# A change to a kernel

A Trainium2 kernel in Tile for eight cores. Each change is traced through the code before it is run; then its result is given, and at the end why.

## The inputs

From the reference program:

~~~python
D_MODEL = 1024
BATCH = 1
SEQ = 256
DEPTH = 2
GROUP_HEADS = 4
HEAD_DIM = 64
GROUP_WIDTH = GROUP_HEADS * HEAD_DIM
N_GROUPS = 4
D_MIX = N_GROUPS * GROUP_WIDTH
BLOCK = 128
RET_CHUNK = 128
MLA_Q_RANK = 256
MLA_KV_RANK = 128
MLA_NOPE = 64
MLA_ROPE = 32
MLA_V = 64
ROPE_BASE = 10000.0
FORGET_BIAS_INIT = 4.0
PEER_HEADS = 8
PEER_KEYS = 128
PEER_EXPERTS = PEER_KEYS * PEER_KEYS
PEER_HALF = 128
PEER_QDIM = 2 * PEER_HALF
PEER_TOPK = 16
PEER_CHUNK = 128
EPS = 1e-6
IN_SPLITS = (GROUP_WIDTH,) * 4 + (GROUP_WIDTH,) * 3 + (GROUP_HEADS,) + (GROUP_WIDTH,) * 3 + (MLA_Q_RANK, MLA_KV_RANK, MLA_ROPE)
D_IN = sum(IN_SPLITS)
kernel_name = 'hybrid_ret_fox_sb_mla_peer'
_drawn_inputs = setup_float32
def setup_float32(seed: int = 0) -> dict:
    key = jax.random.key(0)
    ks = jax.random.split(key, 16)
    f32 = jnp.float32
    def normal(k, shape, scale):
        return jax.random.normal(k, shape, f32) * scale
    def gain(k, shape):
        return 1.0 + 0.02 * jax.random.normal(k, shape, f32)
    return {
        'x': normal(ks[0], (BATCH, SEQ, D_MODEL), 1.0),
        'norm_mix': gain(ks[1], (DEPTH, D_MODEL)),
        'w_in': normal(ks[2], (DEPTH, D_MODEL, D_IN), D_MODEL ** -0.5),
        'b_forget': FORGET_BIAS_INIT + 0.5 * jax.random.normal(ks[3], (DEPTH, GROUP_HEADS), f32),
        'norm_cq': gain(ks[4], (DEPTH, MLA_Q_RANK)),
        'norm_ckv': gain(ks[5], (DEPTH, MLA_KV_RANK)),
        'w_uq': normal(ks[6], (DEPTH, MLA_Q_RANK, GROUP_HEADS * (MLA_NOPE + MLA_ROPE)), MLA_Q_RANK ** -0.5),
        'w_ukv': normal(ks[7], (DEPTH, MLA_KV_RANK, GROUP_HEADS * (MLA_NOPE + MLA_V)), MLA_KV_RANK ** -0.5),
        'head_gain': gain(ks[8], (DEPTH, D_MIX)),
        'w_out': normal(ks[9], (DEPTH, D_MIX, D_MODEL), D_MIX ** -0.5),
        'norm_ffn': gain(ks[10], (DEPTH, D_MODEL)),
        'w_query': normal(ks[11], (DEPTH, D_MODEL, PEER_HEADS * PEER_QDIM), D_MODEL ** -0.5),
        'sub_keys': normal(ks[12], (DEPTH, PEER_HEADS, 2, PEER_KEYS, PEER_HALF), PEER_HALF ** -0.5),
        'expert_u': normal(ks[13], (DEPTH, PEER_EXPERTS, D_MODEL), D_MODEL ** -0.5),
        'expert_v': normal(ks[14], (DEPTH, PEER_EXPERTS, D_MODEL), PEER_HEADS ** -0.5),
        'norm_final': gain(ks[15], (D_MODEL,)),
    }
def setup_float32(seed=0):
    import zlib
    import numpy as np
    out = dict(_drawn_inputs(seed))
    spreads = {}
    factors = {'norm_cq': 3.09, 'norm_final': 2.886}
    for name, (base, spread) in spreads.items():
        noise = np.random.default_rng([zlib.crc32(name.encode()), seed]).standard_normal(out[name].shape)
        drawn = base * np.exp(spread * noise) if base else spread * noise
        out[name] = __import__('jax').numpy.asarray(drawn.astype(out[name].dtype))
    for name, factor in factors.items():
        out[name] = (out[name] * factor).astype(out[name].dtype)
    return out
def setup_inputs():
    return {k: jnp.asarray(v).astype(jnp.bfloat16) for k, v in setup_float32(0).items()}
~~~

## The kernel

This version passes the check below. Parts that the changes do not touch are left out, as marked.

~~~python
import numpy as np
import ml_dtypes
import concourse.bass as bass
from concourse import mybir
from concourse.kernels.custom_comms.mesh import tile_mesh_allgather_device, tile_mesh_alltoall_device
BF = mybir.dt.bfloat16
F32 = mybir.dt.float32
F16 = mybir.dt.float16
I32 = mybir.dt.int32
ACT = mybir.ActivationFunctionType
OP = mybir.AluOpType
AX = mybir.AxisListType
RG = [list(range(8))]
# ... lines 14 to 16 left out
BIG = -1e30
NC_ = 54
RQ, RK, RV, RGT, FQ, FK, FV, FF, SQ, SK, SV, CQ, CKV, KR = (
# ... lines 20 to 58 left out
        st = np.where(rel > 0, 0.0, BIG).astype(f32).reshape(2, 128, 128).transpose(1, 0, 2).reshape(128, 256)
# ... lines 60 to 65 left out
    ident = np.eye(128, dtype=f32)
    kp = np.arange(128)
    uneg = np.where(kp[:, None] >= kp[None, :], -1.0, 0.0).astype(f32)
    kd = np.zeros((128, 256), f32)
    kd[64:128] = r32
    code = (63 - np.arange(NC_)).astype(f32)
# ... lines 72 to 85 left out
def kernel(tc, ins, outs):
    nc = tc.nc
    V, S, G, T, SY = nc.vector, nc.scalar, nc.gpsimd, nc.tensor, nc.sync
# ... lines 89 to 93 left out
    pid = nc.partition_id()
    hd = pid // 2
# ... lines 96 to 103 left out
        tc.manual_schedule(engines={E.PE, E.Activation, E.DVE, E.SP}),
    ):
        def ps(shape, dt=F32):
            return pp.tile(shape, dt, tag="ps", name="ps")
        def f1(name):
            return kp.tile([128, 256], F32, name=name, tag="f1", bufs=6)
# ... lines 110 to 112 left out
        vr = cp.tile([22, 128], BF, name="vr")
# ... lines 114 to 117 left out
        ident, fold_a, fold_d, iota = cb[:, 0:128], cb[:, 128:256], cb[:, 256:384], cb[:, 384:512]
        uneg_b = cb[:, 512:640]
        code1, code2 = cb[:, 640:640 + NC_], cb[:, 640 + NC_:640 + 2 * NC_]
        bfg = cp.tile([1, 2], BF, name="bfg")
        pf = cp.tile([128, 512], F32, name="pf")
        decay, ropeQ, ropeQD = pf[:, 0:256], pf[:, 256:384], pf[:, 384:512]
        cf = cp.tile([128, 512], F32, name="cf")
        ropeK, ropeKD = cf[:, 0:256], cf[:, 256:512]
# ... lines 126 to 146 stand in the diff
            t["kBC"] = wp.tile([128, 8, 128], BF, name="kBC")
            t["cD"] = wp.tile([128, 8, 416], BF, name="cD")
            t["v"] = wp.tile([128, 8, 256], BF, name="vw")
            t["qA"] = wp.tile([128, 8, 128], BF, name="qA")
            t["qBC"] = wp.tile([128, 8, 128], BF, name="qBC")
            t["misc"] = wp.tile([128, 8, 128], BF, name="miscw")
            t["ff"] = wp.tile([128, 8, 4], BF, name="ffw")
            t["uq"] = wp.tile([128, 2, 128], BF, name="uqw")
            t["ukv"] = wp.tile([128, 128], BF, name="ukvw")
            return t
        def win_loads(l, t):
            w = ins["w_in"][l].rearrange("(k p) c -> p k c", p=128)
            def col(dst, base):
                return lambda: slow(SY.dma_start(dst, w[:, :, bass.ds(hd * 64 + base, 64)]))
            def misc():
                SY.dma_start(t["ff"][:], w[:, :, FF:FF + 4])
            def up():
                SY.dma_start(t["uq"][:, :, 0:96], ins["w_uq"][l].rearrange("(c p) f -> p c f", p=128))
                SY.dma_start(t["ukv"][:], ins["w_ukv"][l])
            return [lambda: SY.dma_start(t["cD"][:, 0:4, :], w[:, 0:4, CQ:CQ + 416]),
# ... lines 167 to 174 stand in the diff
            eng.tensor_copy(t["misc"][:, :, 64:96], t["cD"][:, :, 384:416])
            eng.tensor_copy(t["misc"][:, :, 96:112], t["cD"][:, :, 400:416])
            eng.tensor_copy(t["misc"][:, :, 112:128], t["cD"][:, :, 384:400])
            eng.tensor_copy(t["misc"][:, :, 0:1], t["ff"][:, :, bass.ds(hd, 1)])
        def rot_up(t, eng):
            eng.tensor_copy(t["uq"][:, :, 96:112], t["uq"][:, :, 80:96])
            eng.tensor_copy(t["uq"][:, :, 112:128], t["uq"][:, :, 64:80])
        def rot_qk(t, eng):
            for n in ("kA", "qA"):
                eng.tensor_copy(t[n][:, :, 64:96], t[n][:, :, 32:64])
                eng.tensor_copy(t[n][:, :, 96:128], t[n][:, :, 0:32])
        def load_wout(l):
            wo = wp.tile([128, 2, 4, 128], BF, name="wo")
# ... lines 188 to 191 left out
        def load_wq(l):
            wq = wp.tile([128, 8, 256], BF, name="wq")
# ... lines 194 to 198 left out
        def make_keyT(ky):
# ... lines 200 to 202 left out
            keyT = wp.tile([128, 256], F32, name="keyT", bufs=2)
            V.tensor_copy(keyT[:], kt_ps[:])
            return keyT
        chain = {"n": 0, "last": []}
        def slow(d):
            n = chain["n"]
            if n and len(chain["last"]) >= n:
                tc.add_manual_dep(d.ins, chain["last"][-n], mybir.DependencyInfo(
# ... lines 211 to 213 left out
        class Experts:
# ... lines 215 to 218 left out
            def u_dma(self, n):
                for m in range(self.nd, min(16, self.nd + n)):
                    self.un[m] = sp.tile([128, 1024], BF, name="un")
                    slow(SY.dma_start(self.un[m][:], ins["expert_u"][self.l, m * 128:m * 128 + 128, :]))
                self.nd = min(16, self.nd + n)
            def u_tr(self, n, engines="AV"):
                for m in range(self.nt, min(16, self.nt + n)):
                    tp = ps([128, 1024], BF)
# ... lines 227 to 233 stand in the diff
                self.nt = min(16, self.nt + n)
            def step(self, n, engines="AV"):
                for _ in range(n):
                    self.u_tr(1, engines)
                    self.u_dma(1)
            def v_dma(self, n):
                if self.v is None:
                    self.v = wp.tile([128, 16, 1024], BF, name="vexp")
                for m in range(self.nv, min(16, self.nv + n)):
                    slow(SY.dma_start(self.v[:, m, :], ins["expert_v"][self.l, m * 128:m * 128 + 128, :]))
                self.nv = min(16, self.nv + n)
        w = alloc_win()
# ... lines 246 to 257 stand in the diff
        ones_f = cp.tile([128, 128], F32, name="ones_f")
        V.memset(ones_f[:], 1.0)
        neg1_f = cp.tile([128, 128], F32, name="neg1_f")
        V.memset(neg1_f[:], -1.0)
        epst = cp.tile([128, 1], F32, name="epst")
        V.memset(epst[:], EPS)
        bfs = cp.tile([1, 2], F32, name="bfs")
        zcol = cp.tile([128, 4], F32, name="zcol")
# ... lines 266 to 268 left out
        ident_f = cp.tile([128, 128], F32, name="ident_f")
        V.tensor_copy(ident_f[:], ident)
        uneg = cp.tile([128, 128], F32, name="uneg")
        V.tensor_copy(uneg[:], uneg_b)
        iota_i = cp.tile([128, 128, 8], F16, name="iota_i")
        ix = cp.tile([128, 256], I32, name="ix")
        vec = cp.tile([128, 22], F32, name="vec")
        def rsq(out, ss, n, bias):
            S.activation(out, ss, ACT.Ln, bias=bias, scale=1.0 / n)
# ... lines 278 to 298 stand in the diff
            rsq(r[:], ss[:], 1024, epst[:])
            xq = kp.tile([128, 8, 128], F16, name="xq", tag="b2", bufs=4)
            V.tensor_copy(xq[:], X[:, :, bass.ds(own * 128, 128)])
            def projT(wt, rhs, n):
                p = ps([128, n])
                for k in range(8):
                    T.matmul(p[:], wt[:, k, :], rhs[:, k, :], start=(k == 0), stop=(k == 7))
                return p
# ... lines 307 to 319 left out
            ckv = kp.tile([128, 256], F16, name="ckv")
            V.tensor_tensor(ckv[:], p_ckv[:], rrep[:], OP.mult)
            sq = kp.tile([128, 256], F16, name="sq_kv")
            V.tensor_tensor(sq[:], ckv[:], ckv[:], OP.mult)
            cq = kp.tile([128, 2, 128], F16, name="cq")
# ... lines 325 to 330 left out
            T.matmul(p_s[:], ones_b[:], sq[:], start=True, stop=True)
            rkv = f1("rkv")
            rsq(rkv[:], p_s[:], 128, epst[:])
            p_sq = ps([128, 128])
            for c in range(2):
                T.matmul(p_sq[:], ones_b[:], sqq[:, c, :], start=(c == 0), stop=(c == 1))
# ... lines 337 to 342 stand in the diff
            G.tensor_tensor(krs[64:128, :], rrep[64:128, :], ropeKD[64:128, :], OP.mult)
            ropeKr = f1("ropeKr")
            G.tensor_tensor(ropeKr[:], ropeK, rrep[:], OP.mult)
            ropeQr = kp.tile([128, 128], F32, name="ropeQr")
            G.tensor_tensor(ropeQr[:], ropeQ, rqrep, OP.mult)
            kBC = kp.tile([128, 256], F16, name="kBCa")
# ... lines 349 to 357 stand in the diff
                for k in range(8):
# ... lines 359 to 439 stand in the diff
                    T.transpose(tp[:, b, :], e[:, b * 128:b * 128 + 128], ident_h[:])
# ... lines 441 to 479 stand in the diff
            S.activation(y[:, 0, :], O_a[:], ACT.Copy, scale=st[:, 4:5])
            yp = ps([128, 2, 128], F16)
# ... lines 482 to 491 left out
            tile_mesh_allgather_device(tc, yall[:], ysnd[:], "R p f -> S p R f", replica_groups=RG)
            bg(2)
            p = ps([128, 2, 128])
            n = 0
            for c in range(2):
                for h in range(4):
# ... lines 498 to 507 stand in the diff
            for b in range(2):
# ... lines 509 to 526 stand in the diff
            for b in range(2):
                for hf in range(2):
                    T.matmul(sc[:, b, hf, :], qT[:, hf, b * 128:b * 128 + 128], keyT[:, hf * 128:hf * 128 + 128], start=True, stop=True)
            act = kp.tile([128, 16, 256], F16, name="act")
            def mm1(m):
                p = ps([128, 2, 256])
                for i in range(2):
                    for k in range(8):
                        T.matmul(p[:, i, :], uT[:, m + i, k, :], hn[:, k, :], start=(k == 0), stop=(k == 7))
                return p
            def gelu(m, p):
                S.activation(act[:, m:m + 2, :], p[:], ACT.Gelu)
# ... lines 539 to 541 left out
            tidx = kp.tile([128, 2, 2, 16], I32, name="tidx")
            tif = kp.tile([128, 2, 2, 16], F32, name="tif")
            cs = kp.tile([128, 2, NC_], F32, name="cs")
# ... lines 545 to 547 left out
            gx = kp.tile([128, 2, NC_], F32, name="gx")
# ... lines 549 to 556 left out
            def rects(eng, dst, src, b):
                o = 0
                for (a0, a1, nb) in RECTS:
                    na = a1 - a0
                    eng.tensor_tensor(
                        dst[:, b, o:o + na * nb].rearrange("p (a c) -> p a c", a=na),
# ... lines 563 to 585 stand in the diff
            def third_level(b):
                tau = best[:, b, 15:16]
                V.scalar_tensor_tensor(kk[:, b, 0, :], cs[:, b, :], tau, ke[:, b, :], OP.is_ge, OP.mult)
                V.scalar_tensor_tensor(gx[:, b, :], gx[:, b, :], 0.5, code1, OP.mult, OP.add)
                V.scalar_tensor_tensor(kk[:, b, 1, :], cs[:, b, :], tau, gx[:, b, :], OP.is_ge, OP.mult)
# ... lines 591 to 607 left out
            gr = [None, None]
            def select(b):
                p = ps([128, 3, 16])
                lv = lall[b][:].rearrange("p h (k c) -> p (h k) c", c=3)
                for q in range(3):
                    T.matmul(p[:, q, :], lv[:, :, q], sel, start=True, stop=True)
# ... lines 614 to 638 stand in the diff
                    a = act[:, m:m + 4, b * 128:b * 128 + 128].rearrange("p i (r t) -> p i r t", r=8)
                    V.tensor_tensor(a, a, gv[:, m:m + 4], OP.mult)
            orc = [None, None]
            osum = [None, None]
            def mm2(b, between=None):
                osn = kp.tile([128, 1024], F16, name="osn", tag="b2", bufs=4)
                po = [ps([128, 512]) for _ in range(2)]
                for hf in range(2):
# ... lines 647 to 650 left out
                    else:
                        S.activation(osn[:, 512:768], po[1][:, 0:256], ACT.Copy)
                        if between is not None:
                            between()
                        V.tensor_copy(osn[:, 768:1024], po[1][:, 256:512])
                orc[b] = kp.tile([128, 8, 128], F16, name="orc", tag="b2", bufs=4)
                tile_mesh_alltoall_device(tc, orc[b][:], osn[:].rearrange("p (s d) -> p s d", s=8), replica_groups=RG)
            def reduce_x(b):
                p = ps([128, 128])
# ... lines 660 to 693 stand in the diff
        ss0 = kp.tile([128, 2], F32, name="ss0")
        junk = kp.tile([128, 1024], BF, name="junk", tag="b2", bufs=4)
        for b in range(2):
            S.activation(junk[:], x_nat[:, b, :], ACT.Square, accum_out=ss0[:, b:b + 1])
        tps = []
        for k2_ in range(0, 8, 4):
            tp = ps([128, 4, 256], BF)
            tps.append(tp)
        for b in range(2):
            for k in range(8):
                T.transpose(tps[k // 4][:, k % 4, b * 128:b * 128 + 128], x_nat[:, b, k * 128:k * 128 + 128], ident)
        vrp = ps([128, 8], BF)
        T.transpose(vrp[:], vr[0:8, :], ident[0:8, 0:8])
        V.tensor_copy(vec[:, 0:8], vrp[:])
# ... lines 708 to 727 stand in the diff
                    T.transpose(tp[:, b * 128:b * 128 + 128], x_own[:, b, :], ident)
                V.tensor_copy(xres[:], tp[:])
# ... lines 730 to 744 stand in the diff
                nxt["w"] = alloc_win()
                for f in win_loads(1, nxt["w"]):
                    f()
                nxt["wo"] = load_wout(1)
                nxt["wq"], nxt["ky"] = load_wq(1)
                nxt["ex"] = Experts(1)
                nxt["ex"].u_dma(5)
            elif n == 3:
                rot_misc(nxt["w"], V)
                rot_up(nxt["w"], V)
# ... lines 755 to 799 stand in the diff
~~~

## The check

Each version is built for the chip and then run in the instruction-level simulator with its race detector on. The run must end, and the outputs must be finite and agree with the reference within bounds. A version can fail by a data race, a semaphore race, a deadlock, NaN or inf, wrong values, a read of memory that it has not written, or a refusal by the build. The simulator fills memory that was never written with NaN and refuses most reads of bytes that still belong to an earlier tile. Tile gives a tile its slot at its first write; tiles of one tag take their slots in the order in which the code first writes them, while other ready work may be reordered; a deadlock over slots is found when the kernel is built.

## Change 1, to the kernel above

~~~diff
--- before.py
+++ after.py
@@ -126,21 +126,23 @@
         pb = cp.tile([128, 528], BF, name="pb")
         maskb, strictT, sel = pb[:, 0:256], pb[:, 256:512], pb[:, 512:528]
         x_own = cp.tile([128, 2, 128], BF, name="x_own")
-        def load_rows():
-            SY.dma_start(vr[12:16, :], ins["norm_cq"].rearrange("l (c p) -> (l c) p", p=128))
-            SY.dma_start(vr[16:18, :], ins["norm_ckv"][:, :])
-            SY.dma_start(bfg[:], ins["b_forget"].rearrange("l a -> a l"))
-            SY.dma_start(vr[8:9, :], ins["norm_mix"][1:2, bass.ds(pid * 128, 128)])
-            SY.dma_start(vr[9:11, :], ins["norm_ffn"][:, :])
-            SY.dma_start(vr[11:12, :], ins["norm_final"].rearrange("(a p) -> a p", a=1))
-            for l in range(2):
-                for c in range(2):
-                    SY.dma_start(vr[18 + 2 * l + c:19 + 2 * l + c, :].rearrange("a (e d) -> a e d", e=2),
-                                 ins["head_gain"][l:l + 1, :].rearrange("a (e f) -> a e f", e=4)[:, 2 * c:2 * c + 2, bass.ds(hd * 64, 64)])
+        rows = [lambda: SY.dma_start(vr[12:16, :], ins["norm_cq"].rearrange("l (c p) -> (l c) p", p=128)),
+                lambda: SY.dma_start(vr[16:18, :], ins["norm_ckv"][:, :]),
+                lambda: SY.dma_start(bfg[:], ins["b_forget"].rearrange("l a -> a l")),
+                lambda: SY.dma_start(vr[8:9, :], ins["norm_mix"][1:2, bass.ds(pid * 128, 128)]),
+                lambda: SY.dma_start(vr[9:11, :], ins["norm_ffn"][:, :]),
+                lambda: SY.dma_start(vr[11:12, :], ins["norm_final"].rearrange("(a p) -> a p", a=1))]
+        def gain_row(l, c):
+            return lambda: SY.dma_start(vr[18 + 2 * l + c:19 + 2 * l + c, :].rearrange("a (e d) -> a e d", e=2),
+                                        ins["head_gain"][l:l + 1, :].rearrange("a (e f) -> a e f", e=4)[:, 2 * c:2 * c + 2, bass.ds(hd * 64, 64)])
+        rows += [gain_row(l, c) for l in range(2) for c in range(2)]
         def load_tables():
             SY.dma_start(cf[:], d_cf[:, :])
+            rows.pop(0)()
             SY.dma_start(pf[:], d_pf[bass.ds(pid, 1), :, :].rearrange("a p f -> (a p) f"))
+            rows.pop(0)()
             SY.dma_start(pb[:], d_pb[bass.ds(pid, 1), :, :].rearrange("a p f -> (a p) f"))
+            rows.pop(0)()
         def alloc_win():
             t = {}
             t["kA"] = wp.tile([128, 8, 128], BF, name="kA")
@@ -167,8 +169,8 @@
                     lambda: SY.dma_start(t["cD"][:, 4:8, :], w[:, 4:8, CQ:CQ + 416]), misc,
                     col(t["kBC"][:, :, 0:64], FK), col(t["kBC"][:, :, 64:128], SK),
                     col(t["qBC"][:, :, 0:64], FQ), col(t["qBC"][:, :, 64:128], SQ),
-                    col(t["v"][:, :, 0:64], RV), col(t["v"][:, :, 64:128], FV), col(t["v"][:, :, 128:192], SV), up,
-                    col(t["kA"][:, :, 0:64], RK), col(t["qA"][:, :, 0:64], RQ),
+                    col(t["kA"][:, :, 0:64], RK), col(t["qA"][:, :, 0:64], RQ), up,
+                    col(t["v"][:, :, 0:64], RV), col(t["v"][:, :, 64:128], FV), col(t["v"][:, :, 128:192], SV),
                     col(t["v"][:, :, 192:256], RGT)]
         def rot_misc(t, eng):
             eng.memset(t["misc"][:, :, 0:64], 0.0)
@@ -227,7 +229,9 @@
                     for k in range(8):
                         T.transpose(tp[:, k * 128:k * 128 + 128], self.un[m][:, k * 128:k * 128 + 128], ident)
                     dst = self.uT[:, m].rearrange("p k e -> p (k e)")
-                    if engines[m % len(engines)] == "V":
+                    if engines[m % len(engines)] == "P":
+                        G.tensor_copy(dst, tp[:])
+                    elif engines[m % len(engines)] == "V":
                         V.tensor_copy(dst, tp[:])
                     else:
                         S.activation(dst, tp[:], ACT.Copy)
@@ -246,12 +250,15 @@
         lw = win_loads(0, w)
         for f in lw[0:3]:
             f()
-        load_rows()
         for f in lw[3:7]:
             f()
+            if rows:
+                rows.pop(0)()
         load_tables()
         for f in lw[7:]:
             f()
+            if rows:
+                rows.pop(0)()
         SY.dma_start(x_own[:], xsrc[:, :, bass.ds(pid * 128, 128)])
         ones_b = cp.tile([128, 128], BF, name="ones_b")
         V.memset(ones_b[:], 1.0)
@@ -278,21 +285,24 @@
             S.activation(out, out, ACT.Exp, scale=-0.5)
         def ln_exp_tables():
             S.preload_act_table_set("natural_log_exp_and_others")
-        def send_x(xres, gcol):
-            snd = kp.tile([128, 260], F16, name="snd", bufs=2)
-            rcv = kp.tile([128, 8, 260], F16, name="rcv", tag="rcv", bufs=2)
+        def send_x(xres, gcol, between=None):
+            snd = kp.tile([128, 256], F16, name="snd", bufs=2)
+            rcv = kp.tile([128, 8, 256], F16, name="rcv", tag="rcv", bufs=2)
             sq = f1("sqx")
+            V.tensor_scalar(snd[:], xres[:], vec[:, gcol:gcol + 1], None, OP.mult)
             S.activation(sq[:], xres[:], ACT.Square)
-            V.tensor_scalar(snd[:, 0:256], xres[:], vec[:, gcol:gcol + 1], None, OP.mult)
+            tile_mesh_allgather_device(tc, rcv[:], snd[:], "R p f -> S p R f", replica_groups=RG)
             p = ps([128, 2])
             for b in range(2):
                 T.matmul(p[:, b:b + 1], sq[:, b * 128:b * 128 + 128], ones_f[:, 0:1], start=True, stop=True)
-            V.tensor_copy(snd[:, 256:260].bitcast(F32), p[:])
-            tile_mesh_allgather_device(tc, rcv[:].bitcast(I32), snd[:].bitcast(I32), "R p f -> S p R f", replica_groups=RG)
-            return rcv
-        def sumsq(rcv):
+            s2 = kp.tile([128, 2], F32, name="s2", bufs=2)
+            r2 = kp.tile([128, 8, 2], F32, name="r2", bufs=2)
+            V.tensor_copy(s2[:], p[:])
+            tile_mesh_allgather_device(tc, r2[:].bitcast(I32), s2[:].bitcast(I32), "R p f -> S p R f", replica_groups=RG)
+            return rcv, r2
+        def sumsq(r2):
             ss = kp.tile([128, 2], F32, name="ssx", bufs=2)
-            V.tensor_reduce(ss[:], rcv[:, :, 256:260].bitcast(F32).rearrange("p r b -> p b r"), AX.X, OP.add)
+            V.tensor_reduce(ss[:], r2[:].rearrange("p r b -> p b r"), AX.X, OP.add)
             return ss
         def phase_a(l, X, ss, w, wo, xres, bg):
             r = kp.tile([128, 2], F32, name="rA")
@@ -337,6 +347,7 @@
             rcq = kp.tile([128, 128], F32, name="rcq")
             rsq(rcq[:], p_sq[:], 256, epst[:])
             p_qbc = projT(w["qBC"], xq, 128)
+            bg(3)
             ff = kp.tile([1, 3, 256], F32, name="ffrow", tag="ffrow")
             V.tensor_tensor(ff[:, 0, :], p_misc[0:1, :], rrep[0:1, :], OP.mult)
             krs = f1("krs")
@@ -349,9 +360,33 @@
             V.tensor_tensor(kBC[:], p_kbc[:], rrep[:], OP.mult)
             qBC = kp.tile([128, 128], F16, name="qBCa")
             V.scalar_tensor_tensor(qBC[:], p_qbc[:], 0.125, rqrep, OP.mult, OP.mult)
+            p_ka = projT(w["kA"], X, 256)
+            zc = ps([128, 2, 128])
+            T.matmul(zc[:].rearrange("p a b -> p (a b)"), ident, strictT, start=True, stop=False, skip_group_check=True)
+            for b in range(2):
+                T.matmul(zc[:, b, :], kBC[64:128, b * 128:b * 128 + 128], qBC[64:128, :], start=False, stop=False, skip_group_check=True)
+            zf = zc[:].rearrange("p a b -> p (a b)")
+            p_qa = projT(w["qA"], xq, 128)
             S.activation(ff[:, 1, :], ff[:, 0, :], ACT.Abs, bias=bfs[:, l:l + 1])
+            ab = f1("c_ab")
+            S.activation(ab[:], zf, ACT.Abs)
             S.activation(ff[:, 1, :], ff[:, 1, :], ACT.Exp, scale=-1.0)
+            S.activation(ab[:], ab[:], ACT.Exp, scale=-1.0)
+            S.activation(ab[:], ab[:], ACT.Ln, bias=1.0)
             S.activation(ff[:, 1, :], ff[:, 1, :], ACT.Ln, bias=1.0)
+            kD = kp.tile([128, 256], F16, name="kD")
+            ckvn = kp.tile([128, 256], F16, name="ckvn")
+            cqn = kp.tile([128, 2, 128], F16, name="cqn")
+            for c in range(2):
+                V.scalar_tensor_tensor(cqn[:, c, :], cq[:, c, :], vec[:, 12 + 2 * l + c:13 + 2 * l + c], rcq[:], OP.mult, OP.mult)
+            V.scalar_tensor_tensor(ckvn[:], ckv[:], vec[:, 16 + l:17 + l], rkv[:], OP.mult, OP.mult)
+            p_uq = ps([128, 128])
+            for c in range(2):
+                T.matmul(p_uq[:], w["uq"][:, c, :], cqn[:, c, :], start=(c == 0), stop=(c == 1))
+            p_kn = ps([64, 256])
+            T.matmul(p_kn[:], w["ukv"][:, 0:64], ckvn[:], start=True, stop=True)
+            qAp = kp.tile([128, 128], F16, name="qAp")
+            V.tensor_tensor(qAp[:], p_qa[:], ropeQr[:], OP.mult)
             vv = kp.tile([128, 2, 192], F16, name="vv")
             def value(b):
                 p = ps([128, 192])
@@ -359,81 +394,59 @@
                     T.matmul(p[:], X[:, k, b * 128:b * 128 + 128], w["v"][:, k, 0:192], start=(k == 0), stop=(k == 7))
                 return p
             pv = [value(0)]
-            zc = ps([128, 2, 128])
-            T.matmul(zc[:].rearrange("p a b -> p (a b)"), ident, strictT, start=True, stop=False, skip_group_check=True)
-            for b in range(2):
-                T.matmul(zc[:, b, :], kBC[64:128, b * 128:b * 128 + 128], qBC[64:128, :], start=False, stop=False, skip_group_check=True)
-            zf = zc[:].rearrange("p a b -> p (a b)")
-            pv.append(value(1))
-            ab = f1("c_ab")
-            S.activation(ab[:], zf, ACT.Abs)
-            S.activation(ab[:], ab[:], ACT.Exp, scale=-1.0)
-            S.activation(ab[:], ab[:], ACT.Ln, bias=1.0)
-            kD = kp.tile([128, 256], F16, name="kD")
-            ckvn = kp.tile([128, 256], F16, name="ckvn")
-            V.scalar_tensor_tensor(ckvn[:], ckv[:], vec[:, 16 + l:17 + l], rkv[:], OP.mult, OP.mult)
-            cqn = kp.tile([128, 2, 128], F16, name="cqn")
-            for c in range(2):
-                V.scalar_tensor_tensor(cqn[:, c, :], cq[:, c, :], vec[:, 12 + 2 * l + c:13 + 2 * l + c], rcq[:], OP.mult, OP.mult)
+            qDp = kp.tile([128, 128], F16, name="qDp")
+            V.scalar_tensor_tensor(qDp[:], p_uq[:], 96.0 ** -0.5, ropeQD, OP.mult, OP.mult)
+            spl = f1("c_sp")
+            V.scalar_tensor_tensor(spl[:], zf, 0.0, ab[:], OP.max, OP.add)
             V.tensor_scalar(ff[:, 2, :], ff[:, 0, :], bfs[:, l:l + 1], 0.0, OP.add, OP.min)
             V.tensor_tensor_scan(ff[:, 0, :], ff[:, 1, :], ff[:, 2, :], 0.0, OP.add, OP.subtract)
-            p_uq = ps([128, 128])
-            for c in range(2):
-                T.matmul(p_uq[:], w["uq"][:, c, :], cqn[:, c, :], start=(c == 0), stop=(c == 1))
-            p_kn = ps([64, 256])
-            T.matmul(p_kn[:], w["ukv"][:, 0:64], ckvn[:], start=True, stop=True)
-            spl = f1("c_sp")
-            V.scalar_tensor_tensor(spl[:], zf, 0.0, ab[:], OP.max, OP.add)
-            qDp = kp.tile([128, 128], F16, name="qDp")
-            V.scalar_tensor_tensor(qDp[:], p_uq[:], 96.0 ** -0.5, ropeQD, OP.mult, OP.mult)
+            S.activation(kD[0:64, :], p_kn[:], ACT.Copy)
             V.tensor_tensor(kD[64:128, :], p_misc[64:128, :], krs[64:128, :], OP.mult)
-            S.activation(kD[0:64, :], p_kn[:], ACT.Copy)
-            p_ka = projT(w["kA"], X, 256)
-            T.matmul(zc[:, 1, :], uneg[:], spl[:, 128:256], start=False, stop=False, skip_group_check=True)
-            T.matmul(zc[:, 0, :], neg1_f[:], spl[:, 128:256], start=False, stop=False, skip_group_check=True)
-            T.matmul(zc[:, 0, :], uneg[:], spl[:, 0:128], start=False, stop=True, skip_group_check=True)
             p_fd = ps([128, 128])
             T.matmul(p_fd[:], fold_d, qDp[:], start=True, stop=True)
             qD = kp.tile([128, 128], F16, name="qDa")
             S.activation(qD[:], p_fd[:], ACT.Copy)
+            p_fa = ps([128, 128])
+            T.matmul(p_fa[:], fold_a, qAp[:], start=True, stop=True)
+            qA = kp.tile([128, 128], F16, name="qAa")
+            S.activation(qA[:], p_fa[:], ACT.Copy)
+            kA = kp.tile([128, 256], F16, name="kAa")
+            V.tensor_tensor(kA[:], p_ka[:], ropeKr[:], OP.mult)
+            T.matmul(zc[:, 1, :], uneg[:], spl[:, 128:256], start=False, stop=False, skip_group_check=True)
+            T.matmul(zc[:, 0, :], neg1_f[:], spl[:, 128:256], start=False, stop=False, skip_group_check=True)
+            T.matmul(zc[:, 0, :], uneg[:], spl[:, 0:128], start=False, stop=True, skip_group_check=True)
+            sd = ps([128, 256])
+            T.matmul(sd[:], ident, maskb, start=True, stop=False)
+            T.matmul(sd[:], qD[:], kD[:], start=False, stop=True)
             sb = ps([128, 256])
             T.matmul(sb[:], ident, maskb, start=True, stop=False)
             T.matmul(sb[:], qBC[0:64, :], kBC[0:64, :], start=False, stop=False)
             T.matmul(sb[:], ones_f[0:1, :], ff[:, 0, :], start=False, stop=True)
-            for b in range(2):
-                S.activation(vv[:, b, :], pv[b][:], ACT.Copy, scale=r[:, b:b + 1])
-            p_qa = projT(w["qA"], xq, 128)
-            sd = ps([128, 256])
-            T.matmul(sd[:], ident, maskb, start=True, stop=False)
-            T.matmul(sd[:], qD[:], kD[:], start=False, stop=True)
             st = kp.tile([128, 20], F32, name="st")
             wc = kp.tile([128, 256], F16, name="c_w")
             S.activation(wc[:], zf, ACT.Exp)
+            V.tensor_reduce(st[:, 2:3], sd[:], AX.X, OP.max, negate=True)
             V.tensor_reduce(st[:, 1:2], sb[:], AX.X, OP.max, negate=True)
+            sa = ps([128, 2, 128])
+            for b in range(2):
+                T.matmul(sa[:, b, :], kA[:, b * 128:b * 128 + 128], qA[:], start=True, stop=True)
+            pv.append(value(1))
+            eD = kp.tile([128, 256], F16, name="sm_e", bufs=2)
+            S.activation(eD[:], sd[:], ACT.Exp, bias=st[:, 2:3], accum_out=zcol[:, 3:4])
             eB = kp.tile([128, 256], F16, name="sm_e", bufs=2)
             S.activation(eB[:], sb[:], ACT.Exp, bias=st[:, 1:2], accum_out=zcol[:, 1:2])
-            kA = kp.tile([128, 256], F16, name="kAa")
-            qAp = kp.tile([128, 128], F16, name="qAp")
-            V.tensor_tensor(qAp[:], p_qa[:], ropeQr[:], OP.mult)
-            V.tensor_reduce(st[:, 2:3], sd[:], AX.X, OP.max, negate=True)
-            eD = kp.tile([128, 256], F16, name="sm_e", bufs=2)
-            S.activation(eD[:], sd[:], ACT.Exp, bias=st[:, 2:3], accum_out=zcol[:, 3:4])
-            V.tensor_tensor(kA[:], p_ka[:], ropeKr[:], OP.mult)
-            p_fa = ps([128, 128])
-            T.matmul(p_fa[:], fold_a, qAp[:], start=True, stop=True)
+            wa = kp.tile([128, 256], F16, name="a_w")
+            V.tensor_tensor(wa[:], sa[:].rearrange("p a b -> p (a b)"), decay, OP.mult)
             p_g = ps([128, 64])
             for k in range(8):
                 T.matmul(p_g[:], xq[:, k, :], w["v"][:, k, 192:256], start=(k == 0), stop=(k == 7))
             p_vd = ps([128, 2, 64])
             for b in range(2):
                 T.matmul(p_vd[:, b, :], ckvn[:, b * 128:b * 128 + 128], w["ukv"][:, 64:128], start=True, stop=True)
-            qA = kp.tile([128, 128], F16, name="qAa")
-            S.activation(qA[:], p_fa[:], ACT.Copy)
+            S.activation(vv[:, 0, :], pv[0][:], ACT.Copy, scale=r[:, 0:1])
+            V.tensor_scalar(vv[:, 1, :], pv[1][:], r[:, 1:2], None, OP.mult)
             vD = kp.tile([128, 2, 64], F16, name="vD")
             S.activation(vD[:], p_vd[:], ACT.Copy)
-            O = ps([128, 4, 64])
-            for b in range(2):
-                T.matmul(O[:, 2, :], wc[:, b * 128:b * 128 + 128], vv[:, b, 128:192], start=(b == 0), stop=(b == 1))
             def tr_e(e):
                 tp = ps([128, 2, 128], F16)
                 for b in range(2):
@@ -441,39 +454,37 @@
                 eT = kp.tile([128, 2, 128], F16, name="sm_eT", bufs=2)
                 V.tensor_copy(eT[:], tp[:])
                 return eT
+            eDT = tr_e(eD)
+            O = ps([128, 4, 64])
+            for b in range(2):
+                T.matmul(O[:, 0, :], wa[:, b * 128:b * 128 + 128], vv[:, b, 0:64], start=(b == 0), stop=(b == 1))
             eBT = tr_e(eB)
             for b in range(2):
-                T.matmul(O[:, 1, :], eBT[:, b, :], vv[:, b, 64:128], start=(b == 0), stop=(b == 1))
-            eDT = tr_e(eD)
-            sa = ps([128, 2, 128])
-            for b in range(2):
-                T.matmul(sa[:, b, :], kA[:, b * 128:b * 128 + 128], qA[:], start=True, stop=True)
-            for b in range(2):
-                T.matmul(O[:, 3, :], eDT[:, b, :], vD[:, b, :], start=(b == 0), stop=(b == 1))
-            wa = kp.tile([128, 256], F16, name="a_w")
-            V.tensor_tensor(wa[:], sa[:].rearrange("p a b -> p (a b)"), decay, OP.mult)
+                T.matmul(O[:, 2, :], wc[:, b * 128:b * 128 + 128], vv[:, b, 128:192], start=(b == 0), stop=(b == 1))
             g = kp.tile([128, 4, 64], F32, name="gate", tag="f1", bufs=6)
             V.tensor_scalar(g[:, 0, :], p_g[:], rq[:], None, OP.mult)
             V.tensor_scalar(g[:, 1, :], g[:, 0, :], -80.0, None, OP.max)
+            S.activation(g[:, 2, :], g[:, 1, :], ACT.Exp, scale=-1.0)
             osq = f1("osq")
-            S.activation(osq[:, 128:192], O[:, 2, :], ACT.Square, accum_out=st[:, 10:11])
-            S.activation(g[:, 2, :], g[:, 1, :], ACT.Exp, scale=-1.0)
-            for b in range(2):
-                T.matmul(O[:, 0, :], wa[:, b * 128:b * 128 + 128], vv[:, b, 0:64], start=(b == 0), stop=(b == 1))
-            bg(1)
-            V.tensor_scalar(g[:, 2, :], g[:, 2, :], 1.0, None, OP.add)
             O_a = kp.tile([128, 64], F32, name="O_a")
             V.tensor_reduce(st[:, 3:4], O[:, 0, :], AX.X, OP.add)
-            S.activation(osq[:, 64:128], O[:, 1, :], ACT.Square, accum_out=st[:, 9:10])
-            S.activation(osq[:, 192:256], O[:, 3, :], ACT.Square, accum_out=st[:, 11:12])
-            V.reciprocal(g[:, 3, :], g[:, 2, :])
+            for b in range(2):
+                T.matmul(O[:, 3, :], eDT[:, b, :], vD[:, b, :], start=(b == 0), stop=(b == 1))
+            for b in range(2):
+                T.matmul(O[:, 1, :], eBT[:, b, :], vv[:, b, 64:128], start=(b == 0), stop=(b == 1))
+            S.activation(osq[:, 128:192], O[:, 2, :], ACT.Square, accum_out=st[:, 10:11])
             V.tensor_scalar(st[:, 3:4], st[:, 3:4], 1.0 / 64, None, OP.mult)
             V.scalar_tensor_tensor(st[:, 12:16], zcol[:], 64 * EPS, zcol[:], OP.mult, OP.mult)
             V.tensor_scalar(O_a[:], O[:, 0, :], st[:, 3:4], None, OP.subtract)
+            bg(1)
             S.activation(osq[:, 0:64], O_a[:], ACT.Square, accum_out=st[:, 8:9])
+            S.activation(osq[:, 192:256], O[:, 3, :], ACT.Square, accum_out=st[:, 11:12])
+            S.activation(osq[:, 64:128], O[:, 1, :], ACT.Square, accum_out=st[:, 9:10])
+            V.tensor_scalar(g[:, 2, :], g[:, 2, :], 1.0, None, OP.add)
+            V.reciprocal(g[:, 3, :], g[:, 2, :])
+            V.tensor_tensor(st[:, 8:12], st[:, 8:12], st[:, 12:16], OP.add)
             V.tensor_tensor(g[:, 3, :], g[:, 3, :], g[:, 0, :], OP.mult)
             V.tensor_tensor(O_a[:], O_a[:], g[:, 3, :], OP.mult)
-            V.tensor_tensor(st[:, 8:12], st[:, 8:12], st[:, 12:16], OP.add)
             rsq(st[:, 4:8], st[:, 8:12], 64, 0.0)
             y = kp.tile([128, 4, 64], F16, name="y")
             V.tensor_tensor(y[:, 1:4, :], O[:, 1:4, :], st[:, 5:8].unsqueeze(2).to_broadcast([128, 3, 64]), OP.mult)
@@ -498,10 +509,9 @@
                     T.matmul(p[:], wo[:, c, h, :], yall[:, 2 * h:2 * h + 2, c * 128:c * 128 + 128], start=(n == 0), stop=(n == 7))
                     n += 1
             V.tensor_tensor(xres[:], p[:].rearrange("p a b -> p (a b)"), xres[:], OP.add)
-        def phase_c(l, rcv, wq, keyT, ex, xres, bg):
-            X = rcv[:, :, 0:256]
+        def phase_c(l, X, r2, wq, keyT, ex, xres, bg):
             uT = ex.uT
-            ss = sumsq(rcv)
+            ss = sumsq(r2)
             r = kp.tile([128, 2], F32, name="rC")
             rsq(r[:], ss[:], 1024, epst[:])
             dg = kp.tile([128, 2, 128], F32, name="diag", bufs=2)
@@ -509,18 +519,17 @@
                 V.tensor_scalar(dg[:, b, :], ident_f[:], r[:, b:b + 1], None, OP.mult)
             bg(0)
             qT = kp.tile([128, 2, 256], F32, name="qT", tag="b2", bufs=4)
-            p_q = []
-            for hf in range(2):
+            def query(hf):
                 p = ps([128, 256])
                 for k in range(8):
                     T.matmul(p[:], wq[:, k, hf * 128:hf * 128 + 128], X[:, k, :], start=(k == 0), stop=(k == 7))
-                p_q.append(p)
-            S.activation(qT[:, 0, :], p_q[0][:], ACT.Copy)
+                S.activation(qT[:, hf, :], p[:], ACT.Copy)
+            query(0)
             p_rep = ps([128, 256])
             T.matmul(p_rep[:], ones_f[:], dg[:].rearrange("p a b -> p (a b)"), start=True, stop=True)
-            S.activation(qT[:, 1, :], p_q[1][:], ACT.Copy)
             rrep = kp.tile([128, 256], F16, name="rrb")
             S.activation(rrep[:], p_rep[:], ACT.Copy)
+            query(1)
             hn = kp.tile([128, 8, 256], F16, name="hn", tag="b4", bufs=3)
             V.tensor_tensor(hn[:], X[:], rrep[:].unsqueeze(1).to_broadcast([128, 8, 256]), OP.mult)
             sc = ps([128, 2, 2, 128])
@@ -563,23 +572,25 @@
                         src[:, b, 0, a0:a1].unsqueeze(2).to_broadcast([128, na, nb]),
                         src[:, b, 1, 0:nb].unsqueeze(1).to_broadcast([128, na, nb]), OP.add)
                     o += na * nb
-            def first_level(b):
+            def first_a(b):
                 V.scalar_tensor_tensor(s_i[:, b].rearrange("p b c -> p (b c)").bitcast(I32),
                                        sc[:, b].rearrange("p b c -> p (b c)").bitcast(I32), -128, ix[:], OP.bitwise_and, OP.bitwise_or)
                 for hf in range(2):
                     V.max(top[:, b, hf, 0:8], s_i[:, b, hf, :])
+            def first_b(b):
                 for hf in range(2):
                     V.match_replace(s_r[:, b, hf, :], top[:, b, hf, 0:8], s_i[:, b, hf, :], -3e38)
                 for hf in range(2):
                     V.max(top[:, b, hf, 8:16], s_r[:, b, hf, :])
                 V.tensor_scalar(tidx[:, b], top[:, b].bitcast(I32), 127, None, OP.bitwise_and)
                 rects(V, cs, top, b)
-                G.tensor_copy(tif[:, b], tidx[:, b])
-                G.tensor_scalar(tif[:, b, 0, :], tif[:, b, 0, :], 128.0, None, OP.mult)
+                V.tensor_scalar(gx[:, b, :], cs[:, b, :], cs[:, b, 0:1], None, OP.subtract)
+                S.activation(gx[:, b, :], gx[:, b, :], ACT.Exp, scale=r[:, b:b + 1])
+                G.tensor_scalar(tif[:, b, 0, :], tidx[:, b, 0, :], 128.0, None, OP.mult)
+                G.tensor_copy(tif[:, b, 1, :], tidx[:, b, 1, :])
                 rects(G, ke, tif, b)
                 G.tensor_tensor(ke[:, b, :], ke[:, b, :], code2, OP.add)
             def second_level(b):
-                V.tensor_scalar(gx[:, b, :], cs[:, b, :], cs[:, b, 0:1], None, OP.subtract)
                 V.max(best[:, b, 0:8], cs[:, b, :])
                 V.match_replace(c2[:, b, :], best[:, b, 0:8], cs[:, b, :], -3e38)
                 V.max(best[:, b, 8:16], c2[:, b, :])
@@ -614,25 +625,28 @@
                 sl = kp.tile([128, 3, 16], F16, name="sl", bufs=2)
                 V.tensor_copy(sl[:], p[:])
                 return sl
-            def build_g(b, sl):
-                gs = kp.tile([128, 8, 16, 16], F16, name="gs", tag="b4", bufs=3)
-                for t0 in (0, 8):
-                    J = kp.tile([128, 128, 8], F16, name="J", bufs=2)
-                    A0 = kp.tile([128, 128, 8], F16, name="A0", bufs=1)
-                    A = kp.tile([128, 128, 8], F16, name="A", bufs=2)
-                    def bc(q):
-                        return sl[:, q, t0:t0 + 8].unsqueeze(1).to_broadcast([128, 128, 8])
-                    V.tensor_tensor(A0[:], iota_i[:], bc(1), OP.is_equal)
-                    V.tensor_tensor(J[:], iota_i[:], bc(0), OP.is_equal)
-                    V.tensor_tensor(A[:], A0[:], bc(2), OP.mult)
-                    for t1 in (0, 4):
-                        p = ps([128, 4, 128])
-                        for t in range(4):
-                            T.matmul(p[:, t, :], J[:, :, t1 + t], A[:, :, t1 + t], start=True, stop=True)
-                        S.activation(gs[:, :, :, t0 + t1:t0 + t1 + 4].rearrange("p s i t -> p (s i) t"),
-                                     p[:].rearrange("p t i -> p i t"), ACT.Copy)
-                gr[b] = kp.tile([128, 8, 256], F16, name="gr", bufs=2)
-                tile_mesh_alltoall_device(tc, gr[b][:], gs[:].rearrange("p s i t -> p s (i t)"), replica_groups=RG)
+            gsv = [None, None]
+            def build_g(b, sl, t0):
+                if t0 == 0:
+                    gsv[b] = kp.tile([128, 8, 16, 16], F16, name="gs", tag="b4", bufs=3)
+                gs = gsv[b]
+                J = kp.tile([128, 128, 8], F16, name="J", bufs=2)
+                A0 = kp.tile([128, 128, 8], F16, name="A0", bufs=1)
+                A = kp.tile([128, 128, 8], F16, name="A", bufs=2)
+                def bc(q):
+                    return sl[:, q, t0:t0 + 8].unsqueeze(1).to_broadcast([128, 128, 8])
+                V.tensor_tensor(A0[:], iota_i[:], bc(1), OP.is_equal)
+                V.tensor_tensor(J[:], iota_i[:], bc(0), OP.is_equal)
+                V.tensor_tensor(A[:], A0[:], bc(2), OP.mult)
+                for t1 in (0, 4):
+                    p = ps([128, 4, 128])
+                    for t in range(4):
+                        T.matmul(p[:, t, :], J[:, :, t1 + t], A[:, :, t1 + t], start=True, stop=True)
+                    S.activation(gs[:, :, :, t0 + t1:t0 + t1 + 4].rearrange("p s i t -> p (s i) t"),
+                                 p[:].rearrange("p t i -> p i t"), ACT.Copy)
+                if t0 == 8:
+                    gr[b] = kp.tile([128, 8, 256], F16, name="gr", bufs=2)
+                    tile_mesh_alltoall_device(tc, gr[b][:], gs[:].rearrange("p s i t -> p s (i t)"), replica_groups=RG)
             def weigh(b):
                 gv = gr[b][:].rearrange("p r (i t) -> p i r t", i=16)
                 for m in range(0, 16, 4):
@@ -660,34 +674,42 @@
                 for k in range(8):
                     T.matmul(p[:], orc[b][:, k, :], ident_h[:], start=(k == 0), stop=(k == 7))
                 V.tensor_tensor(xres[:, b * 128:b * 128 + 128], p[:], xres[:, b * 128:b * 128 + 128], OP.add)
-            p1 = [mm1(m) for m in (0, 2, 4)]
-            first_level(0)
+            p1 = {m: mm1(m) for m in (0, 2, 4)}
+            first_a(0)
+            first_b(0)
             second_level(0)
-            S.activation(gx[:, 0, :], gx[:, 0, :], ACT.Exp, scale=r[:, 0:1])
-            first_level(1)
+            first_a(1)
             third_level(0)
+            first_b(1)
+            p1[6] = mm1(6)
+            for m in (0, 2, 4, 6):
+                gelu(m, p1[m])
+            bg(1)
+            s0 = select(0)
+            p1[8] = mm1(8)
+            gelu(8, p1[8])
+            build_g(0, s0, 0)
+            p1[10] = mm1(10)
+            gelu(10, p1[10])
+            build_g(0, s0, 8)
             second_level(1)
-            S.activation(gx[:, 1, :], gx[:, 1, :], ACT.Exp, scale=r[:, 1:2])
-            for p, m in zip(p1, (0, 2, 4)):
-                gelu(m, p)
-            bg(1)
-            for m in (6, 8, 10):
-                gelu(m, mm1(m))
             third_level(1)
-            s0 = select(0)
             gelu(12, mm1(12))
-            build_g(0, s0)
-            s1 = select(1)
             gelu(14, mm1(14))
             ln_exp_tables()
-            build_g(1, s1)
+            s1 = select(1)
+            weigh(0)
+            build_g(1, s1, 0)
+            build_g(1, s1, 8)
             bg(2)
-            weigh(0)
             mm2(0, lambda: weigh(1))
             bg(3)
             mm2(1)
             reduce_x(0)
-            bg(4)
+            if l == 0:
+                bg(4)
+            else:
+                finish(0)
             reduce_x(1)
         ln_exp_tables()
         X0 = kp.tile([128, 8, 256], F16, name="X0", tag="b4", bufs=3)
@@ -708,20 +730,21 @@
         for k in range(8):
             V.tensor_scalar(X0[:, k, :], tps[k // 4][:, k % 4, :], vec[:, k:k + 1], None, OP.mult)
         rot_misc(w, G)
-        vrp = ps([128, 22], BF)
-        T.transpose(vrp[:], vr[:], ident[0:22, 0:22])
-        V.tensor_copy(vec[:, 8:22], vrp[:, 8:22])
-        V.tensor_copy(bfs[:], bfg[:])
+        rot_qk(w, G)
         rot_up(w, G)
-        rot_qk(w, G)
         ex = Experts(0)
         ex.u_dma(5)
         wo = load_wout(0)
         wq, ky = load_wq(0)
         xres = kp.tile([128, 256], F32, name="xres")
         def bg_a0(n):
-            if n == 1:
-                ex.step(4)
+            if n == 3:
+                vrp = ps([128, 22], BF)
+                T.transpose(vrp[:], vr[:], ident[0:22, 0:22])
+                V.tensor_copy(vec[:, 8:22], vrp[:, 8:22])
+                V.tensor_copy(bfs[:], bfg[:])
+            elif n == 1:
+                ex.step(4, "A")
             else:
                 tp = ps([128, 256], BF)
                 for b in range(2):
@@ -730,15 +753,41 @@
                 V.tensor_copy(ix[:, 0:128], iota)
                 V.tensor_copy(ix[:, 128:256], iota)
                 V.tensor_copy(iota_i[:], iota.unsqueeze(2).to_broadcast([128, 128, 8]))
-                ex.step(2, "A")
+                ex.step(3, "AV")
+        fo = kp.tile([128, 2, 8, 128], BF, name="fo", tag="b4", bufs=3)
+        def finish(b):
+            xg = kp.tile([128, 128], F32, name="xg", tag="f1", bufs=6)
+            xb = xres[:, b * 128:b * 128 + 128]
+            V.tensor_scalar(xg[:], xb, vec[:, 11:12], None, OP.mult)
+            sq = kp.tile([128, 128], F32, name="sqf", tag="f1", bufs=6)
+            S.activation(sq[:], xb, ACT.Square)
+            fs = kp.tile([128, 130], F16, name="fs", bufs=2)
+            fr = kp.tile([128, 8, 130], F16, name="fr", tag="b2", bufs=4)
+            tpf = ps([128, 128])
+            T.transpose(tpf[:], xg[:], ident_f[:])
+            p = ps([128, 2])
+            T.matmul(p[:, 0:1], sq[:], ones_f[:, 0:1], start=True, stop=True)
+            S.activation(fs[:, 0:128], tpf[:], ACT.Copy)
+            V.tensor_copy(fs[:, 128:130].bitcast(F32), p[:, 0:1])
+            tile_mesh_allgather_device(tc, fr[:].bitcast(I32), fs[:].bitcast(I32), "R p f -> S p R f", replica_groups=RG)
+            fin[b] = fr
+        def write_out(b):
+            fr = fin[b]
+            ss = kp.tile([128, 1], F32, name="ssf", bufs=2)
+            V.tensor_reduce(ss[:], fr[:, :, 128:130].bitcast(F32).rearrange("p r b -> p b r"), AX.X, OP.add)
+            r = kp.tile([128, 1], F32, name="rF", bufs=2)
+            rsq(r[:], ss[:], 1024, epst[:])
+            V.tensor_scalar(fo[:, b], fr[:, :, 0:128], r[:, 0:1], None, OP.mult)
+            SY.dma_start(outs[0][0, b * 128:b * 128 + 128, :], fo[:, b].rearrange("p k c -> p (k c)"))
+        fin = [None, None]
         phase_a(0, X0, ss0, w, wo, xres, bg_a0)
-        rcv = send_x(xres, 9)
+        rcv, r2 = send_x(xres, 9)
         keyT = make_keyT(ky)
-        ex.step(3)
+        ex.step(4)
         nxt = {}
         def bg_c0(n):
             if n == 0:
-                ex.step(7)
+                ex.step(4)
                 ex.v_dma(16)
             elif n == 1:
                 chain["n"] = 2
@@ -755,45 +804,29 @@
                 rot_qk(nxt["w"], V)
             elif n == 4:
                 nxt["ex"].step(2)
-        phase_c(0, rcv, wq, keyT, ex, xres, bg_c0)
+        phase_c(0, rcv, r2, wq, keyT, ex, xres, bg_c0)
         ex, w, wo, wq = nxt["ex"], nxt["w"], nxt["wo"], nxt["wq"]
-        rcv = send_x(xres, 8)
+        rcv, r2 = send_x(xres, 8)
         keyT = make_keyT(nxt["ky"])
+        ex.step(3)
+        ss = sumsq(r2)
+        def bg_a1(n):
+            if n == 3:
+                chain["n"] = 3
+                ex.v_dma(6)
+            elif n == 1:
+                ex.step(3, "A")
+                ex.v_dma(4)
+            else:
+                ex.step(3)
+        phase_a(1, rcv[:], ss, w, wo, xres, bg_a1)
+        rcv, r2 = send_x(xres, 10)
         ex.step(4)
-        ss = sumsq(rcv)
-        def bg_a1(n):
-            if n == 1:
-                ex.v_dma(10)
-                return
-            ex.step(5)
-            ex.v_dma(3)
-        phase_a(1, rcv[:, :, 0:256], ss, w, wo, xres, bg_a1)
-        rcv = send_x(xres, 10)
-        ex.step(5)
-        ex.v_dma(16)
-        phase_c(1, rcv, wq, keyT, ex, xres, lambda n: None)
-        xg = f1("xg")
-        V.tensor_scalar(xg[:], xres[:], vec[:, 11:12], None, OP.mult)
-        sq = f1("sqx")
-        S.activation(sq[:], xres[:], ACT.Square)
-        fs = kp.tile([128, 260], F16, name="fs")
-        fr = kp.tile([128, 8, 260], F16, name="fr", tag="rcv", bufs=2)
-        tpf = ps([128, 2, 128])
-        for b in range(2):
-            T.transpose(tpf[:, b, :], xg[:, b * 128:b * 128 + 128], ident_f[:])
-        p = ps([128, 2])
-        for b in range(2):
-            T.matmul(p[:, b:b + 1], sq[:, b * 128:b * 128 + 128], ones_f[:, 0:1], start=True, stop=True)
-        S.activation(fs[:, 0:256], tpf[:].rearrange("p a b -> p (a b)"), ACT.Copy)
-        V.tensor_copy(fs[:, 256:260].bitcast(F32), p[:])
-        tile_mesh_allgather_device(tc, fr[:].bitcast(I32), fs[:].bitcast(I32), "R p f -> S p R f", replica_groups=RG)
-        ss = sumsq(fr)
-        r = kp.tile([128, 2], F32, name="rF")
-        rsq(r[:], ss[:], 1024, epst[:])
-        fo = kp.tile([128, 2, 8, 128], BF, name="fo", tag="b4", bufs=3)
-        for b in range(2):
-            if b:
-                S.activation(fo[:, b], fr[:, :, b * 128:b * 128 + 128], ACT.Copy, scale=r[:, b:b + 1])
-            else:
-                V.tensor_scalar(fo[:, b], fr[:, :, b * 128:b * 128 + 128], r[:, b:b + 1], None, OP.mult)
-            SY.dma_start(outs[0][0, b * 128:b * 128 + 128, :], fo[:, b].rearrange("p k c -> p (k c)"))
+        def bg_c1(n):
+            if n == 0:
+                ex.step(1)
+                ex.v_dma(16)
+        phase_c(1, rcv, r2, wq, keyT, ex, xres, bg_c1)
+        finish(1)
+        write_out(0)
+        write_out(1)
~~~

### Trace

1. The diff, hunk by hunk.
 - Rows: `load_rows` becomes a list `rows` of ten lambdas, popped between the weight loads. Touches `vr`, `bfg`.
 - `win_loads`: `kA`, `qA`, `up` now come before the `v` loads.
 - `u_tr`: new branch "P", a `G.tensor_copy` from a PSUM tile.
 - `send_x`/`sumsq`: 256-column `snd`/`rcv`, plus a second gather of `s2` into `r2`.
 - `phase_a`: `bg(3)` added; projections, scores and outputs reordered. Tags `ps` and `f1`.
 - `phase_c`: `X, r2` as arguments; `query`; `first_a`/`first_b`; `build_g` split by `t0`; new tail with `finish(0)`.
 - Start: `vec[:, 8:22]` and `bfs` are now written in `bg_a0(3)`.
 - Background: new step counts in `bg_a0`, `bg_c0`, `bg_a1`, `bg_c1` and between the phases.
 - End: `finish` and `write_out` per half; tiles `fs`, `fr` (tag `b2`), `fo` (tag `b4`).

2. Are all ten rows loaded? `win_loads` returns 14 entries: two for `cD`, `misc`, four for `kBC`/`qBC`, then `kA`, `qA`, `up`, and four for `v`. `lw[3:7]` pops 4, `load_tables` pops 3, and `lw[7:]` has 7 trips, of which 3 pop. 4 + 3 + 3 = 10, against 6 lambdas plus 4 `gain_row`. Every row of `vr[8:22]` is filled, and the list is not empty at an unguarded pop.

3. Does anything read `vec[:, 8:22]` or `bfs` before `bg(3)`? The printed readers in `phase_a` are `cqn`, `ckvn`, the `Abs` with `bias=bfs[:, l:l+1]` and the `tensor_scalar` into `ff[:, 2, :]`, all after `bg(3)`. `send_x(xres, 9)` is later. The bodies of `load_wout` and the y evacuation are left out. The gain rows are sliced at `hd * 64`, one head's own, whereas `wo` holds all four heads, so the printed layout gives no cause to suspect `load_wout`.

4. The "P" branch: the Trainium skill (PSUM) says GpSimd cannot access PSUM. Does any call take it? The printed `engines` values are "A", "AV" and the default "AV". No trip selects "P", so that instruction is never emitted.

5. `send_x`: `V.tensor_scalar(snd[:], ...)` fills all 256 columns before the gather. `s2` is filled from `p`, whose two columns are both written by matmuls. `r2` is [128, 8, 2] F32, reduced as "p b r" to [128, 2]. All slices of `rcv[:, :, 0:256]` became `X` or `rcv[:]`, with equal shapes.

6. PSUM slots in `phase_a`, in code order: at `p_qbc` the printed live tiles are `p_misc`, `p_kbc`, `p_qbc`; `vrp` makes 4. After `kBC`/`qBC`: `p_misc`, `p_ka`, `zc`, `p_qa`, then `p_uq`, `p_kn` make 6. `qAp` frees one before `value(0)`, so 6 again. `kD` frees `p_misc` and `p_kn`. Later `zc`, `pv0`, `sd`, `sb` make 4, and after `wc` frees `zc`, `sa` and `pv1` give 5. Each tile is one bank; 6 of 8 banks. The pool's own `bufs` is left out. Each evacuation precedes, in code order, the allocation that needs it, so no cycle shows.

7. `zc` accumulation: one `start=True` over the bank, later matmuls `start=False`; `p_qa` and others are in other tiles. The reads by `Abs` and `spl` precede the `uneg` matmuls, which depend on `spl`. The PSUM page of the Trainium skill allows a synchronised read in mid-group.

8. Tag `f1`, 6 slots: at `spl`, the printed live tiles are `krs`, `ropeKr`, `ab`, `spl`; `g` and `osq` come after `kA` and the `spl` matmuls. It fits.

9. Tail of `phase_c`: `sc` is last read in `first_a(1)`, before `mm1(6)`. At most `sc` and three `p1`, then four `p1`, are live. `lall[0]` comes from `third_level(0)` before `select(0)`, `lall[1]` likewise. `gsv[b]` is created at `t0 == 0` and read at 8. `G.tensor_scalar` on `tidx` has SBUF operands only. No fault there.

10. `finish`: `fs` has 128 + 2 F16 columns, with the F32 at byte 256; `fr` rows are 260 bytes, so the F32 views stay 4-byte aligned. Only `p[:, 0:1]` is read and it is written. Of the `b2` tiles in layer 1, `qT`, `osn0`, `orc0`, `osn1`, `orc1`, `fr0`, `fr1` come in this order; each reuse follows its predecessor's last reader. `fo` takes its `b4` slot only at `write_out(0)`, after `hn` is dead.

11. Do the transposes cover all 16 blocks of `uT` before `mm1` reads them? `step(n)` runs `u_tr(1)` n times, each advancing `nt` by one, and `uT[:, m]` is written only for `m < nt`.
 - Before the change, layer 0: `step(4)` in `bg(1)`, `step(2)` in `bg(2)`, `step(3)` after `make_keyT`, `step(7)` in `bg_c0(0)`: 4 + 2 + 3 + 7 = 16.
 - After, layer 0: `step(4, "A")` covers m = 0..3, `step(3, "AV")` 4..6, `ex.step(4)` 7..10, `bg_c0(0)`'s `ex.step(4)` 11..14. The sum is 15.
 - After, layer 1: `step(2)` in `bg_c0(4)`, `step(3)`, `step(3, "A")`, `step(3)`, `step(4)`, and `step(1)` in `bg_c1(0)`: 2 + 3 + 3 + 3 + 4 + 1 = 16.

12. Could another call do layer 0's block 15? `bg_a0(3)` only handles `vrp`, `vec` and `bfs`. `bg_c0` for n = 1, 3 and 4 touches only `nxt[...]`. The new `bg_c1` acts on layer 1's `ex`. `Experts.__init__` is left out, but the old sum for layer 0 and the new sum for layer 1 are each exactly 16, which fits `nt` starting at 0. `un[15]` is loaded by `u_dma`, yet never transposed.

13. The reader: `gelu(14, mm1(14))` in `phase_c(0)` runs `T.matmul(p[:, i, :], uT[:, m + i, k, :], ...)` with m = 14, i = 1, hence `uT[:, 15, 0..7, :]`. No printed instruction writes these bytes in layer 0. The simulator fills such memory with NaN, and the matmul would carry it through `act`, `weigh` and `mm2` into `xres`.

14. Weighing: the row loads, slots, banks and new tiles hold. The missing sixteenth transpose of layer 0 is certain on every schedule and on every core, being a count in Python. The first thing met is the matmul's read of the never-written block 15; NaN would be only its consequence. The forecast is an unwritten read.

Verdict before the run: it reads memory that it has not written, or goes out of bounds (chance of passing: 4 in 100).

### Result

The version read memory that it had not written, or went out of bounds.

~~~text
concourse.bass_interp.WorkerFailure: Worker process crashed during simulation: 1 (exit code 1), 2 (exit code 1), 3 (exit code 1), 4 (exit code 1), 5 (exit code 1), 6 (exit code 1), 7 (exit code 1), 8 (exit code 1)
Worker 1 raised RuntimeError: Attempt to read data for sbuf tensor uT_235 (id: 39) accessed memory that's uninitialized
(The other workers' errors are in this exception's `raised`, and on stderr.)
~~~

## Trying a fix

Steps 11 to 13 found this fault. The message's uT_235 is likely layer 0's `uT`: its steps sum to 4 + 3 + 4 + 4 = 15, so `uT[:, 15]` is unwritten when `mm1(14)` reads it. `bg_c0(0)`, the last call before those matmuls, can supply the missing step.

~~~diff
--- before.py
+++ after.py
@@ -788,5 +788,5 @@
         def bg_c0(n):
             if n == 0:
-                ex.step(4)
+                ex.step(5)
                 ex.v_dma(16)
             elif n == 1:
~~~

Layer 0 now counts 4 + 3 + 4 + 5 = 16, and block 15 is transposed from `un[15]`, already loaded. One more `ps` tile is evacuated at once, before the query tiles, and no new buffer appears. Layer 1 already counts 16. The remaining risk is a fault that the early stop hid, in `finish(0)` and `fr` between the last collectives. None shows in the printed lines. Chance of passing: 86 in 100.

The patched version passed the check.

The run confirms the cause: with a sixteenth step in layer 0 the kernel passes in the simulator (it was not run on a chip). The patch cures the fault, gives up nothing of the change, and by the same count `ex.step(4)` after `make_keyT` could have taken the step as well (not run). The text before the run calls `bg_c0(0)` "the last call before those matmuls"; `bg(1)` also comes before `mm1(14)`, but steps no block of layer 0.

## Why change 1 failed

The rule is the code's own: every one of the 16 blocks of `uT` that `mm1` reads must be written in its layer. Before the change the layer-0 calls, 4 + 2 + 3 + 7, met it. A chip would be harmed too (not run): the code would multiply `hn` by whatever bytes lay in that block, so 128 of this core's 2048 experts would be wrong in layer 0.

The trace in hindsight. The forecast was right, and by the real cause, found in steps 11 to 13. The start of `nt` at 0 rests on the left-out lines of `Experts`, as step 12 says; the message and the pass after a change of one number bear it out. The open doubts about rows, the unused "P" branch, the slot order and the tail of `phase_c` are settled only as far as the simulator goes: the patched version keeps all those lines. Step 6's PSUM count and step 3's remark on `load_wout` rest partly on left-out lines. Step 10's list of `b2` tiles for layer 1 is incomplete: `xq` in `phase_a` has `tag="b2"` too and comes before `qT`, and so have `s_i` and `s_r` in left-out lines of `phase_c`, which come between `qT` and `osn0`; the printed readers of `xq` end in `phase_a`, those of `s_i` and `s_r` in `first_b`, before `osn0`, so the step's conclusion stands. Step 12 says that `bg_c0` for n = 1, 3 and 4 touches only `nxt[...]`, but n = 1 also sets `chain["n"] = 2`; that steps no block, so its conclusion stands too.

To carry over. When a change redistributes a fixed amount of background work over several callbacks, add up the calls per layer against the number of blocks the consumer reads, here 16, before and after the change.
